# A change to a kernel

A Trainium2 kernel in raw Bass. Each change is traced through the code before it is run; then its result is given, and at the end why.

## The inputs

From the reference program:

~~~python
D_MODEL = 1024
BATCH = 1
SEQ = 1024
DEPTH = 2
GRID_W = 64
CTX_LEN = 256
EPS = 1e-6
ATTN_QBLOCK = 128
ROPE_BASE = 10000.0
MLA_HEADS = 8
MLA_Q_RANK = 384
MLA_KV_RANK = 256
MLA_NOPE = 64
MLA_ROPE = 32
MLA_V = 64
ROPE_PAIRS = MLA_ROPE // 4
MLSTM_HEADS = 4
MLSTM_DH = 128
MLSTM_CONV = 3
MLSTM_CHUNK = 64
GLA_HEADS = 4
GLA_DK = 64
GLA_DV = 128
GLA_GATE_RANK = 16
GLA_TAU = 16.0
GLA_CHUNK = 64
NA_HEADS = 8
NA_DH = 64
NA_KH = 8
NA_KW = 16
BRANCH_A = MLA_HEADS * MLA_V
BRANCH_B = MLSTM_HEADS * MLSTM_DH
BRANCH_C = GLA_HEADS * GLA_DV
BRANCH_D = NA_HEADS * NA_DH
EVEN_SPLITS = (MLA_Q_RANK, MLA_KV_RANK, MLA_ROPE, BRANCH_B, BRANCH_B, BRANCH_B, BRANCH_B, 4 * MLSTM_HEADS, BRANCH_A + BRANCH_B)
ODD_SPLITS = (GLA_HEADS * GLA_DK, GLA_HEADS * GLA_DK, BRANCH_C, 2 * GLA_GATE_RANK, BRANCH_D, BRANCH_D, BRANCH_D, BRANCH_C + BRANCH_D)
EVEN_IN = sum(EVEN_SPLITS)
ODD_IN = sum(ODD_SPLITS)
DEPTH_2 = 1
N_MEM = 256
MEM_HEADS = 4
MEM_HEAD_DIM = 128
LRU_BLOCK = 64
def setup_inputs(seed=0):
    out = dict(first_inputs(seed))
    for name, value in second_inputs(seed + 1).items():
        if name != "x":
            out[name + "_2"] = value
    return out
def setup_inputs(seed=0):
    import zlib
    import numpy as np
    out = dict(_drawn_inputs(seed))
    spreads = {}
    factors = {'l0_norm': 5.104,
     'l0_b_mod': 2.871,
     'l0_mla_q_norm': 8.0,
     'l0_mla_w_uq': 4.925,
     'l0_mla_kv_norm': 8.0,
     'l0_mlstm_conv_b': 8.0,
     'l0_mlstm_b_i': 8.0,
     'l0_mlstm_norm': 6.343,
     'l1_norm': 3.585,
     'l1_b_mod': 3.457,
     'l1_gla_norm': 7.071,
     'l1_na_rpb': 8.0,
     'g_mix_2': 2.896,
     'b_gate_2': 23.756,
     'conv_b_2': 2.951,
     'b_rg_a_2': 57.2,
     'b_rg_x_2': 54.913,
     'rel_bias_2': 8.0,
     'g_mem_2': 8.0,
     'g_mlp_2': 4.398}
    for name, (base, spread) in spreads.items():
        noise = np.random.default_rng([zlib.crc32(name.encode()), seed]).standard_normal(out[name].shape)
        drawn = base * np.exp(spread * noise) if base else spread * noise
        out[name] = __import__('jax').numpy.asarray(drawn.astype(out[name].dtype))
    for name, factor in factors.items():
        out[name] = (out[name] * factor).astype(out[name].dtype)
    return out
~~~

## The kernel

This version passes the check below. Parts that the changes do not touch are left out, as marked.

~~~python
import math
from contextlib import ExitStack
import numpy as np
import concourse.bass as bass
from concourse import mybir
F32 = mybir.dt.float32
ALU = mybir.AluOpType
ACT = mybir.ActivationFunctionType
AX = mybir.AxisListType.X
P = 128
D = 1024
KD = D // P
NCTX, NLAT = 256, 1024
T = NCTX + NLAT
# ... lines 15 to 21 stand in the diff
    whole, top = None, 0
    held, sems, kept = None, [], None
    spent, spent_by = [], None
def retire_semaphores():
    Memory.spent, Memory.spent_by = Memory.sems, Memory.held
    Memory.sems, Memory.held = [], ExitStack()
# ... lines 28 to 32 left out
    Memory.spent, Memory.spent_by = [], None
class Stage:
# ... lines 35 to 41 left out
        Memory.top = self.bottom
        return self.stack.__exit__(*e)
    def sb(self, name, shape, dt=F32):
        words = 1
        for n in shape[1:]:
            words *= n
        a = Memory.whole[0:shape[0], Memory.top:Memory.top + words]
        Memory.top += -(-words // 8) * 8
        assert Memory.top <= WORDS, (self.name, name, Memory.top)
        dims = " ".join(f"d{n}" for n in range(len(shape) - 1))
        return a.rearrange(f"p ({dims}) -> p {dims}", **{f"d{n}": w for n, w in enumerate(shape[1:])})
    def ps(self, name, shape, dt=F32):
        return self.stack.enter_context(self.nc.psum_tensor(f"{self.name}_{name}", shape, dt))
    def sem(self, name):
        self.sems.append(Memory.held.enter_context(self.nc.semaphore(f"{self.name}_{name}")))
        Memory.sems.append(self.sems[-1])
        return self.sems[-1]
    def queue_sem(self, name):
        return Memory.kept.enter_context(self.nc.semaphore(f"{self.name}_{name}"))
    def go_to(self, at):
        assert Memory.top <= at, (Memory.top, at)
        Memory.top = at
# ... lines 64 to 69 left out
        last = nc.tensor.matmul(bank[:, t:t + 1], acc[:, t * P:(t + 1) * P], ones[:, 0:1], start=True, stop=True)
# ... lines 71 to 73 left out
        last = nc.tensor.matmul(bank[:, a * P:(a + 1) * P], rcol[:, t:t + 1].broadcast_to([P, P]), ident[:], start=True, stop=True)
# ... lines 75 to 80 left out
def modulation(nc, name, io, mod, gain, U, H, rcol, ones, ident, eps, at, h_late, w_first, banks):
    NC = NB = 4
    with Stage(nc, name) as s:
# ... lines 84 to 104 left out
        h_dram = io["h"].rearrange("p (k t) -> p k t", k=KD)
# ... lines 106 to 244 left out
    at = {nc_: i for i, nc_ in enumerate(seq)}
# ... lines 246 to 261 left out
        S = s.sb("S", [P, 2, 3, 512])
        sq = s.sb("sq", [P, 2, 512])
        g, gf = s.sb("g", [P, KD]), s.sb("gf", [P, KD])
        total = s.sb("total", [P, NLAT])
        bank = lambda n: banks[:, n, :]
        kept = [[H[:, 2 * i:2 * i + 2, 0:256] for i in range(3)], [U[:, 2 * i:2 * i + 2, 0:256] for i in range(3)]]
# ... lines 268 to 543 left out
        stored = [s.sem(f"stored{b}") for b in range(2)]
# ... lines 545 to 571 left out
    def __init__(self, q, keys, vt, out, bias=None):
        self.q, self.keys, self.vt, self.out, self.bias = q, keys, vt, out, bias
# ... lines 574 to 580 left out
    tiles, CH, evc = [], [], [0]
# ... lines 582 to 594 left out
def mla_block(nc, name, U, H, io, v_dram, a_dram, n_dram, f_dram, o_dram, mod, gain, rcol, mod1, ones, ident, eps, ahead, h_late, w_first, banks):
    TILES, CH, evc = mla_stream()
    NT, NCH, NW, NE = len(TILES), len(CH), 7, 2
# ... lines 598 to 605 left out
    nkt = [TT if t >= 2 else 2 for _, t in groups]
# ... lines 607 to 610 left out
    scale = 96 ** -0.5
    with Stage(nc, name) as s:
# ... lines 613 to 617 left out
        RING, K, V = 0, 7680, 7680 + 5120
# ... lines 619 to 632 left out
        top, low, raw = part(V, 2, P), part(V + 2 * P, 2, P), part(V + 4 * P, 2, 2 * P)
# ... lines 634 to 642 left out
        S = [banks[:, 3 * a:3 * a + 3].rearrange("p b t -> p (b t)") for a in range(2)]
        TR, B7 = banks[:, 6], banks[:, 7]
        w_ready = [s.sem(f"w_ready{i}") for i in range(NW)]
        stored = [s.sem(f"stored{i}") for i in range(NE)]
# ... lines 647 to 655 left out
        scored, topped, top_tr, maxed, max_mm, max_row, lowered, exped, partial, pv, o_raw, oev = (
            s.sem(c) for c in ("scored", "topped", "top_tr", "maxed", "max_mm", "max_row", "lowered", "exped", "partial", "pv", "o_raw", "oev"))
# ... lines 658 to 1209 left out
    CH = []
# ... lines 1211 to 1219 left out
def mlstm_block(nc, name, U, H, io, v_dram, a_dram, n_dram, f_dram, o_dram, mod, mod1, gain, rcol, ones, ident, eps, ahead, ahead_at, o_out):
    DH = 128
    scale = DH ** -0.5
    TILES, CH, fill = mlstm_stream()
    NT, NCH, NW, NO = len(TILES), len(CH), 4, 8
# ... lines 1225 to 1238 left out
    orders = [list(range(TT)), [1, 0] + list(range(TT - 1, 1, -1))]
# ... lines 1240 to 1242 left out
    OUT_BANK = {"P1": 4, "P6": 4, "P7": 4, "P4": 4, "P5": 5, "P3": 5, "ctx": 6, "P2": 6}
# ... lines 1244 to 1250 left out
    with Stage(nc, name) as s:
# ... lines 1252 to 1257 left out
        mask = s.sb("mask", [P, 2, P])
# ... lines 1259 to 1270 left out
        flat = hs[:].rearrange("p h t c -> p (h t c)")
        total, osq = flat[:, 0:T], flat[:, T:T + 1024].rearrange("p (a t) -> p a t", a=2)
# ... lines 1273 to 1275 left out
        banks = s.ps("banks", [P, 8, 512])
# ... lines 1277 to 1279 left out
        kept = [Tw(4, 1), Tw(4, 2), Tw(4, 3)]
        ulat = U[:, :, NCTX:T]
        unused = U[:].rearrange("p k t -> p (k t)")
        early = v1[:].rearrange("p a t c -> p (a t c)")
# ... lines 1284 to 1294 left out
        scored, kwed, argued, exped, weighed, pv, stated, combed = (
            s.sem(c) for c in ("scored", "kwed", "argued", "exped", "weighed", "pv", "stated", "combed"))
        sgd, hmd, sqd, ssd, rooted, normed = (s.sem(c) for c in ("sgd", "hmd", "sqd", "ssd", "rooted", "normed"))
        osqd, added, ssum, rootc = (s.sem(c) for c in ("osqd", "added", "ssum", "rootc"))
        h_in = [s.sem(f"h_in{i}") for i in range(3)]
        a_in = [s.sem(f"a_in{i}") for i in range(2)]
        ysil, zsil, y_tr, ymul, ydone, omm, oadd = (s.sem(c) for c in ("ysil", "zsil", "y_tr", "ymul", "ydone", "omm", "oadd"))
# ... lines 1302 to 1733 left out
        def _(dve):
# ... lines 1735 to 1970 left out
            for q in range(NO // 2):
# ... lines 1972 to 1974 left out
                B = banks[:, OUT_BANK["ctx"], :]
# ... lines 1976 to 2022 left out
    last, prior = {}, {}
    for x in BR:
        prior[x] = last.get(branch_bank(x[1], x[2]))
        last[branch_bank(x[1], x[2])] = x
# ... lines 2027 to 2032 left out
    last, prior = {}, []
    for i, (p, c) in enumerate(OUT_SEQ):
        prior.append(last.get(bank_of(p, c)))
        last[bank_of(p, c)] = i
    return prior
def l1_chunks():
# ... lines 2039 to 2042 left out
    for n in range(0, len(tiles), 2):
        what, j = tiles[n]
        kind = "tm" if what in ("gv", "nv") else "fm"
        if what in ("gv", "gk", "nk", "nv"):
            out.append((n + 1, kind, 0, NCTX, what, j, "ctx"))
# ... lines 2048 to 2055 stand in the diff
    end_of = {0: NGA}
    for n, c in enumerate(CH):
# ... lines 2058 to 2062 left out
    pair_no = {t: p for p, t in enumerate(pairs)}
    NA = end_of[8]
# ... lines 2065 to 2070 stand in the diff
    place_of = []
    for n, c in enumerate(CH):
# ... lines 2073 to 2075 left out
    orders = [list(range(TT)), [1, 0] + list(range(TT - 1, 1, -1))]
    slots = [(ch, n, orders[chains[ch][1]][n]) for n in range(TT) for ch in range(4)]
    NS = len(slots)
    lat = [n >= 2 for _, n, _ in slots]
    early, NB = range(NA, NA + 2), NA + 2
    rest = NCH - NB
# ... lines 2082 to 2101 stand in the diff
        qz = H[:, 0:6, 0:256].rearrange("p n (h t) -> p n h t", h=2)
        att = H[:, 6:8, 0:256].rearrange("p n (h t) -> p n h t", h=2)
        Tw = lambda i, kk: H[:, 2 * i + kk // 2, NCTX + 512 * (kk % 2):NCTX + 512 * (kk % 2) + 512]
        S1 = Tw(3, 0)
        kept = [Tw(3, 1), Tw(3, 2), Tw(3, 3)]
        ulat = U[:, :, NCTX:T]
        GL = s.ps("GL", [P, 4, 512])
# ... lines 2109 to 2114 left out
        stored = [s.sem(f"stored{i}") for i in range(NE)]
        spreaded, lifted, normed = s.sem("spreaded"), s.sem("lifted"), s.sem("normed")
        gated, absed, logged, cum = (s.sem(c) for c in ("gated", "absed", "logged", "cum"))
# ... lines 2118 to 2125 stand in the diff
            if n_dve[n]:
# ... lines 2127 to 2272 left out
        def _(sp):
# ... lines 2274 to 2279 left out
            sp.dma_start(mask[:].rearrange("p a i h t -> p (a i h t)"), io["gla_mask"]).then_inc(const_in, 16)
            hv = h_dram.rearrange("p (k t) -> p k t", k=KD)
            for i in range(4):
                sp.dma_start(hv[:, 2 * i:2 * i + 2, :], H[:, 2 * i:2 * i + 2, NCTX:T]).then_inc(h_out[i], 16)
            for n in range(NCH):
                for j in range(NT - NW):
                    if end_of[j] == n + 1:
# ... lines 2287 to 2292 stand in the diff
        def _(pool):
# ... lines 2294 to 2314 left out
        def _(pe):
            def gates(p):
# ... lines 2317 to 2323 left out
                nc.tensor.matmul(GL[:, p % 4, 0:n], wg[:, d * 256 + hp * P:d * 256 + (hp + 1) * P], ga[:, o:o + n],
                                 start=True, stop=True).then_inc(gated, 1)
            def scores(i):
                ch, n, c = slots[i]
                pe.wait_ge(prep, i + 1)
# ... lines 2329 to 2338 stand in the diff
                hp, d = chains[ch]
                OU = GL[:, 2 + i % 2, :]
# ... lines 2341 to 2351 left out
            for c, (o, wd) in enumerate(thirds()):
                spread(nc, GL[:, c], rcol, ident, range(o // P, (o + wd) // P)).then_inc(spreaded, 1)
# ... lines 2354 to 2370 left out
        def _(act):
            def soft(p):
# ... lines 2373 to 2377 left out
                nc.scalar.activation(t1[:, p % 2, 0:n], GL[:, p % 4, 0:n], ACT.Abs, bias=bg[:, hp, d:d + 1]).then_inc(absed, 1)
# ... lines 2379 to 2381 left out
                nc.scalar.activation(t1[:, p % 2, 0:n], t1[:, p % 2, 0:n], ACT.Ln, bias=1.0).then_inc(logged, 1)
            def decays(i):
                ch, n, c = slots[i]
                hp, d = chains[ch]
                act.wait_ge(argd, i + 1)
                if i >= 2:
                    act.wait_ge(prep, i - 1)
                e, a = ex[:, i % 2, :], ar[:, i % 2, :]
                bc = b[:, ch, c * P:(c + 1) * P]
                end = c * P + (P - 1 if d == 0 else 0)
                nc.scalar.activation(dl[:, ch, n:n + 1], b[:, ch, end:end + 1], ACT.Exp, scale=1.0 / 16)
# ... lines 2393 to 2401 stand in the diff
                    act.wait_ge(lifted, KD * c + k + 1)
                    for a, n, v in halves_of(o, wd):
                        last = nc.scalar.activation(U[:, k, a:a + n], U[:, k, a:a + n], ACT.Identity, bias=mod1[:, k, v:v + 1])
# ... lines 2405 to 2426 left out
        def _(dve):
# ... lines 2428 to 2439 left out
            def arguments(i):
                ch, n, c = slots[i]
                d = chains[ch][1]
                if i >= 2:
# ... lines 2444 to 2464 stand in the diff
                kc = k[:, hp, c * P:(c + 1) * P]
                e = ex[:, i % 2, :]
                dve.wait_ge(exped, i + 1)
# ... lines 2468 to 2470 left out
                if not lat[i]:
                    last.then_inc(prep, 1)
                    return
                nc.vector.tensor_tensor(e[:, 128:256], e[:, 128:256], kc, ALU.mult)
                if i >= 3:
# ... lines 2476 to 2503 stand in the diff
                hp, d = chains[ch]
                OU = GL[:, 2 + i % 2, :]
                dve.wait_ge(pv, i + 1)
                if lat[i]:
                    dst = osum[:, 2 * hp:2 * hp + 2, (c - 2) * P:(c - 1) * P]
# ... lines 2509 to 2549 left out
            for n in range(NA):
                add(dve, n)
                if n >= NGA:
                    while done < len(pieces) * (n - NGA + 1) // (NA - NGA):
# ... lines 2554 to 2561 stand in the diff
            for n in early:
                add(dve, n)
# ... lines 2564 to 2575 left out
            state(NS - 1)
# ... lines 2577 to 2586 stand in the diff
    def strided(r, b, n, dil):
        return slice(r + dil * P * b, r + dil * P * b + dil * (P * n - 1) + 1, dil)
# ... lines 2589 to 2595 left out
def l2_stream():
# ... lines 2597 to 2602 left out
    CH, first, end, whole, cost, pairs = [], {}, {}, {}, [0.0], []
# ... lines 2604 to 2622 left out
    CH[1], CH[2] = CH[2], CH[1]
# ... lines 2624 to 2627 left out
    fill, at = [], len(head)
# ... lines 2629 to 2634 left out
def latent_block(nc, name, U, H, io, gates_dram, od_dram, dt_dram, rep_dram, h_dram, y_dram, rcol, ones, ident, eps, ahead, banks, from_na, w_at, squares, last_gate, gf, gx):
    TILES, CH, first_of, end_of, whole_at, fill, pairs = l2_stream()
# ... lines 2637 to 2640 left out
    NW, NE = 4, 3
# ... lines 2642 to 2645 left out
    ev_of = {n: i for i, n in enumerate(gate_chunks)}
# ... lines 2647 to 2656 left out
    scale = 64 ** -0.5
    mscale = P ** -0.5
    SUMUP = (50, 55)
    with Stage(nc, name) as s:
        yl = s.sb("yl", [P, 6, NLAT])
        ylf = yl[:].rearrange("p a t -> p (a t)")
        kept = [ylf[:, 512 * i:512 * i + 512] for i in range(3)]
# ... lines 2664 to 2678 left out
        ODD, EVEN, BIAS, LATE = 0, 6144, 12288, 12288 + 2560
# ... lines 2680 to 2682 left out
        bias, bias2 = part(BIAS, 8, 256), part(BIAS + 2048, 4, P)
# ... lines 2684 to 2687 left out
        prT = s.sb("prT", [P, 2, 512])
# ... lines 2689 to 2705 left out
        prod, S, TR, O = banks[:, 0:2], banks[:, 2:4], banks[:, 4:6], banks[:, 6:8]
# ... lines 2707 to 2711 left out
        stored = [s.sem(f"stored{i}") for i in range(NE)]
# ... lines 2713 to 2720 left out
        scored, maxed, exped, normed, trans, copied, pv, oev = (
            s.sem(c) for c in ("scored", "maxed", "exped", "normed", "trans", "copied", "pv", "oev"))
        hot_in, dt_out, rep_out, bias_in, o_in = (s.queue_sem(c) for c in ("hot_in", "dt_out", "rep_out", "bias_in", "o_in"))
        total = prT[:].rearrange("p a t -> p (a t)")
        osqd, added, ssum, rootc, rinvd = (s.sem(c) for c in ("osqd", "added", "ssum", "rootc", "rinvd"))
# ... lines 2726 to 3833 left out
NA_FIRST = {0: (0, 0), 1: (0, 2), 2: (0, 4), 3: (8, 12), 4: (8, 14)}
# ... lines 3835 to 3841 stand in the diff
    wide = [640 if NA_UNITS[u][2] == 2 else 512 for _, u in slots]
    keys = [NCTX + n for n in wide]
    nkt = [n // P for n in keys]
    nb = [(2 * n + 3) // 4 for n in nkt]
# ... lines 3846 to 3850 left out
    by_act = [sum(on_act[:n]) for n in range(len(batch) + 1)]
    by_dve = [n - by_act[n] for n in range(len(batch) + 1)]
    NO, GATE0 = 8, 8
    with Stage(nc, name) as s:
# ... lines 3855 to 3861 stand in the diff
        gl, gm = s.sb("gl", [P, 4]), s.sb("gm", [P, KD])
        gcol, rc = s.sb("gcol", [P, 32]), s.sb("rc", [P, 4, 8])
        mx, nm, sums, inv = (s.sb(c, [P, 4]) for c in ("mx", "nm", "sums", "inv"))
# ... lines 3865 to 3874 stand in the diff
        total = flat[:, 0:2048].rearrange("p (a t) -> p a t", a=2)
        sq = early[:, 0:2048].rearrange("p (a i t) -> p a i t", a=2, i=2)
        msq = early[:, 3584:3584 + 2048].rearrange("p (k t) -> p k t", k=KD)
# ... lines 3878 to 3884 left out
        S = [banks[:, 2 * h:2 * h + 2].rearrange("p b t -> p (b t)") for h in range(2)]
        gl_in, gf_in, zn_in, mem_in = (s.sem(c) for c in ("gl_in", "gf_in", "zn_in", "mem_in"))
        zg_in, zn_first = s.sem("zg_in"), s.sem("zn_first")
        mid_in, edge_in = ([s.sem(f"{c}{i}") for i in range(2)] for c in ("mid_in", "edge_in"))
        kv_in, v_in = ([s.sem(f"{c}{i}") for i in range(2)] for c in ("kv_in", "v_in"))
        w_ready = [s.sem(f"w_ready{i}") for i in range(4)]
        osqd, osum1, grooted, ginv, zsil, zn_up, ygla = (
            s.sem(c) for c in ("osqd", "osum1", "grooted", "ginv", "zsil", "zn_up", "ygla"))
        cleared = s.sem("cleared")
        scored, biased, maxed, exped, trans, cp_act, cp_dve, inverted, pv, oev = (
            s.sem(c) for c in ("scored", "biased", "maxed", "exped", "trans", "cp_act", "cp_dve", "inverted", "pv", "oev"))
        omm, oadd, sqd, added, ssum, rooted, msqd, msum, mrooted, minv, mspread = (
# ... lines 3897 to 3906 left out
        def _(sp):
            def load_keys(p):
                sp.dma_start(q[:, p % 2, :], nq_dram[p * P:(p + 1) * P, :]).then_inc(kv_in[p % 2], 16)
                sp.dma_start(k[:, p % 2, :], nk_dram[p * P:(p + 1) * P, :]).then_inc(kv_in[p % 2], 16)
            def load_values(p):
                sp.dma_start(v[:, p % 2], nv_dram.rearrange("(j p) c -> p j c", p=P)[:, :, p * P:(p + 1) * P]).then_inc(v_in[p % 2], 16)
# ... lines 3913 to 3923 left out
            def border(e):
# ... lines 3925 to 3927 left out
                for h in range(2):
                    for rr in range(2):
# ... lines 3930 to 3941 stand in the diff
            sp.dma_start(gl[:], io["l1_gla_norm"]).then_inc(gl_in, 16)
            for j in range(4):
                sp.dma_start(zg[j], z_dram[j * P:(j + 1) * P, NCTX:T]).then_inc(zg_in, 16)
            for j in range(1, 4):
                sp.dma_start(zn[:, j, :], z_dram[(4 + j) * P:(5 + j) * P, NCTX:T]).then_inc(zn_in, 16)
            load_keys(1)
            load_values(1)
            sp.dma_start(gf, io["final_norm"]).then_inc(gf_in, 16)
            sp.dma_start(gm[:], io["g_mem"]).then_inc(gf_in, 16)
            sp.dma_start(gx, io["g_mix"]).then_inc(gf_in, 16)
# ... lines 3952 to 4036 left out
        def _(pe):
# ... lines 4038 to 4051 stand in the diff
                pieces = [(0, 0, 256), (256, a, 256), (512, a + 256, wide[i] - 256)]
                for o, c, n in pieces:
                    for h in range(2):
                        r = slice(64 * h, 64 * h + 64)
# ... lines 4056 to 4058 left out
            def turn(i, which):
                for b in which:
                    m = first_b[i] + b
                    tiles = [(x // nkt[i], x % nkt[i]) for x in range(4 * b, min(4 * b + 4, 2 * nkt[i]))]
                    pe.wait_ge(exped, 2 * i + tiles[-1][0] + 1)
# ... lines 4064 to 4068 left out
            def weigh(i):
                p, u = slots[i]
                s0 = NA_UNITS[u][1]
                vt = [0, 1] + [2 + s0 // 2 + t for t in range(wide[i] // P)]
# ... lines 4073 to 4076 left out
                    pe.wait_ge(v_in[p % 2], 16 * (p // 2 + 1))
# ... lines 4078 to 4113 stand in the diff
                    for kk in range(KD):
                        last = nc.tensor.matmul(banks[:, 4, c:c + 1], msq[:, kk, c * P:(c + 1) * P], ones[:, 0:1],
# ... lines 4116 to 4179 left out
        def _(act):
            def soft(i):
                for h in range(2):
                    act.wait_ge(maxed, 2 * i + h + 1)
                    c = 2 * (i % 2) + h
                    if i >= 2 and h == 0:
                        act.wait_ge(inverted, i - 1)
                    nc.scalar.activation(pr[:, i % 2, h, 0:keys[i]], pr[:, i % 2, h, 0:keys[i]], ACT.Exp, bias=nm[:, c:c + 1], scale=1.0,
                                         accum_out=sums[:, c:c + 1]).then_inc(exped, 1)
            def copy(i):
                for b in range(nb[i]):
# ... lines 4191 to 4196 left out
                    n = min(4, 2 * nkt[i] - 4 * b)
# ... lines 4198 to 4208 stand in the diff
            for i in range(NS):
# ... lines 4210 to 4212 left out
                if i == 1:
                    act.wait_ge(zg_in, 64)
                    for j in range(4):
                        last = nc.scalar.activation(zg[j], zg[j], ACT.Silu)
                    last.then_inc(zsil, 1)
                if i == 4:
                    act.wait_ge(zn_in, 48)
# ... lines 4220 to 4225 stand in the diff
                nc.scalar.activation(msq, mem, ACT.Square).then_inc(msqd, 1)
            def memory_root():
                act.wait_ge(msum, 1)
                nc.scalar.activation(rc[:, 3, 0:2], banks[:, 4, 0:2], ACT.Sqrt, bias=eps, scale=1.0 / D).then_inc(mrooted, 1)
            act.wait_ge(gf_in, 48)
            memory_square()
            for f, i in enumerate(OUT_ENDS[:-1]):
# ... lines 4233 to 4244 left out
                if OUT_SEQ[i] == (2, "P4"):
                    act.wait_ge(ssum, 1)
                    nc.scalar.activation(rc[:, 0, 0:4], banks[:, 6, 0:4], ACT.Sqrt, bias=eps, scale=1.0 / D).then_inc(rooted, 1)
# ... lines 4248 to 4250 left out
        def _(dve):
# ... lines 4252 to 4280 left out
            def inverse(i):
# ... lines 4282 to 4285 left out
                nc.vector.reciprocal(inv[:, c:c + 2], sums[:, c:c + 2]).then_inc(inverted, 1)
            def outputs(i):
                p, u = slots[i]
                dve.wait_ge(pv, i + 1)
                if u == 0 and p < 2:
                    dve.wait_ge(zn_up, p + 1)
                uu = NA_UNITS[u][0]
                to, B = zn[:, p, uu * P:(uu + 1) * P], banks[:, 6 + i % 2]
                nc.vector.tensor_tensor(to, B[:, P:2 * P], to, ALU.mult)
                if 0 <= i - GATE0 < 16:
                    j, o = divmod(2 * (i - GATE0), 8)
                    dve.wait_ge(ygla, j + 1)
# ... lines 4298 to 4300 left out
                nc.vector.tensor_tensor(to, B[:, 0:P], to, ALU.mult).then_inc(oev, 1)
            dve.wait_ge(cleared, 3)
            for i in range(-2, NS + 1):
                if i + 2 < NS:
# ... lines 4305 to 4311 stand in the diff
                if 0 <= i + 1 < NS:
                    copy(i + 1)
                    inverse(i + 1)
            def memory_inverse():
# ... lines 4316 to 4329 left out
            def mix_end():
                nc.vector.tensor_tensor(xt3[3], zn[:, 3, 512:1024], osum[:, 3, 512:1024], ALU.subtract).then_inc(mixed_end, 1)
                dve.drain()
                nc.vector.tensor_tensor(xt2[3], xt3[3], osum[:, 3, 0:512], ALU.add).then_inc(mixed_end, 1)
                dve.drain()
                nc.vector.tensor_tensor(xt4[3], zn[:, 3, 0:512], xt2[3], ALU.subtract).then_inc(mixed_end, 1)
# ... lines 4336 to 4381 left out
def lower_layers(nc, io, scratch, H, U, rcol, ones, ident, eps, to_lat, lat_w, gf, gx):
    with Stage(nc, "lower") as s:
        mod, mod1, gain = s.sb("mod", [P, 3 * KD, 2]), s.sb("mod1", [P, 3 * KD, 2]), s.sb("gain", [P, KD, 2])
        h_late, w_first = [s.sem(f"h_late{i}") for i in range(3)], [s.sem(f"w_first{i}") for i in range(4)]
        first = ExitStack()
        banks = first.enter_context(nc.psum_tensor("mla_banks", [P, 8, 512], F32))
        modulation(nc, "mod0", io, mod, gain, U, H, rcol, ones[:], ident[:], eps[:], 7680, h_late, w_first, banks)
        mv, ma, mn, mf, ao = scratch("mv", [T, 512]), scratch("ma", [8, T]), scratch("mn", [8, T]), scratch("mf", [8, T]), scratch("ao", [512, T])
        ahead, ahead_at = [s.sem(f"ahead{i}") for i in range(2)], Memory.top + KV_WEIGHTS
# ... lines 4391 to 4393 left out
        mlstm_block(nc, "mls", U, H, io, mv, ma, mn, mf, ao, mod, mod1, gain, rcol, ones, ident, eps[:], ahead, ahead_at, o_out)
        nqd, nkd, nvd, zd = scratch("nq", [512, NLAT]), scratch("nk", [512, T]), scratch("nv", [T, 512]), scratch("z1", [D, T])
        with Stage(nc, "odd") as s1:
            osum = s1.sb("osum", [P, 4, NLAT])
# ... lines 4398 to 4408 stand in the diff
        return nc.dram_tensor(f"scratch_{name}", list(shape), F32, kind="Internal").ap()
    Memory.held, Memory.kept, Memory.sems, Memory.top = ExitStack(), ExitStack(), [], 0
    with Memory.kept, nc.sbuf_tensor("sbuf", [P, WORDS], F32) as whole, \
            Stage(nc, "keep") as s:
        Memory.whole = whole
        H = s.sb("H", [P, KD, T])
        U = s.sb("U", [P, KD, T])
        ones, ident, eps = s.sb("ones", [P, P]), s.sb("ident", [P, P]), s.sb("eps", [P, 1])
        rcol = s.sb("rcol", [P, 16])
        gf, gx = s.sb("gf", [P, KD])[:], s.sb("gx", [P, KD])[:]
        lat_w = Memory.top + LAT_WEIGHTS
        to_lat = Memory.kept.enter_context(nc.semaphore("to_lat"))
        banks, squares, last_gate = lower_layers(nc, io, scratch, H, U, rcol, ones, ident, eps, to_lat, lat_w, gf, gx)
        free_spent()
        retire_semaphores()
        ahead, ahead_at = s.sem("ahead"), lat_w
# ... lines 4425 to 4432 left out
def tile_fm(w, mult=2):
# ... lines 4434 to 4541 left out
    io = {n[3:]: nc.dram_tensor(n, list(v.shape), mybir.dt.from_np(v.dtype), kind="ExternalInput").ap()
          for n, v in arrays.items()}
# ... lines 4544 to 4547 left out
~~~

## The check

Each version is built for the chip and then run in the instruction-level simulator with its race detector on. The run must end, and the outputs must be finite and agree with the reference within bounds. A version can fail by a data race, a semaphore race, a deadlock, NaN or inf, wrong values, a read of memory that it has not written, or a refusal by the build. The simulator fills memory that was never written with NaN and refuses most reads of bytes that still belong to an earlier tile.

## Change 1, to the kernel above

~~~diff
--- before.py
+++ after.py
@@ -15,7 +15,7 @@
 TT = T // P
 EPS = 1e-6
 NEG = -1e30
-WORDS = 51200
+WORDS = 53200
 LAT_WEIGHTS = 6256
 KV_WEIGHTS = 7680 + 5120 + 2560 + 1280 + 6400 + 3072
 class Memory:
@@ -2048,8 +2048,11 @@
         for c in TURNS:
             out.append((n + 1, kind, NCTX, 512, what, j, c))
     return out
+QB, QW = 4, P // 4
+EQ = 384 + QB * QB
 NA_SCALE = 64 ** -0.5
-def gla_layer(nc, name, U, H, io, nq_dram, nk_dram, nv_dram, z_dram, h_dram, osum, mod1, gain, rcol, ident):
+NA_KEYS = 10240
+def gla_layer(nc, name, U, H, io, nq_dram, nk_dram, nv_dram, z_dram, h_dram, osum, mod1, gain, rcol, ident, first_in):
     CH = l1_chunks()
     first_of = {c[0]: n for n, c in reversed(list(enumerate(CH)))}
     NCH, NGA = len(CH), 3
@@ -2065,6 +2068,7 @@
     NW, NE = 3, 2
     to_dram = [n for n, c in enumerate(CH) if c[4] in ("nk", "nq", "nv", "z") and (c[6] == "ctx" or c[6] in GIVES)]
     ev_of = {n: i for i, n in enumerate(to_dram)}
+    first_z = min(n for n in to_dram if CH[n][4] == "z")
     by_dve = [c[6] in ADDS for c in CH]
     n_dve = [sum(by_dve[:n]) for n in range(NCH + 1)]
     n_act = [n - n_dve[n] for n in range(NCH + 1)]
@@ -2082,20 +2086,24 @@
     fill = [range(NB + k * rest // NS, NB + (k + 1) * rest // NS) for k in range(NS)]
     pieces = [(ch, o, w) for ch in range(4) for o, w in chunks(0, T)]
     with Stage(nc, name) as s:
+        next_keys = Memory.top + NA_KEYS
         q, k = s.sb("q", [P, 2, NLAT]), s.sb("k", [P, 2, T])
         v = s.sb("v", [P, TT, 512])
         place = osum.rearrange("p h t -> p (h t)")
         ga, wg = place[0:32, 0:T], place[0:32, T:T + 512]
         t1, t2 = (place[:, o:o + 1024].rearrange("p (a t) -> p a t", a=2) for o in (T + 512, T + 1536))
         bg = s.sb("bg", [P, 2, 2])
+        dl = s.sb("dl", [P, 4, TT])
+        kd = s.sb("kd", [P, 2, P])
+        s.go_to(next_keys)
+        first_keys = s.sb("first_keys", [P, NLAT + T])
         keep = s.sb("keep", [P, 2, 512])
-        mask = s.sb("mask", [P, 2, 8, 2, 16])
+        mask = s.sb("mask", [P, 2, QB, 2, QW])
         b = s.sb("b", [P, 4, T])
-        dl = s.sb("dl", [P, 4, TT])
-        ar = s.sb("ar", [P, 2, 448])
-        ex = s.sb("ex", [P, 2, 704])
-        kd, kdT = s.sb("kd", [P, 2, P]), s.sb("kdT", [P, 2, P])
-        ks = s.sb("ks", [P, 2, 8, P])
+        ar = s.sb("ar", [P, 2, 384 + QB * QB])
+        ex = s.sb("ex", [P, 2, 640 + QB * QB])
+        kdT = s.sb("kdT", [P, 2, P])
+        ks = s.sb("ks", [P, 2, QB, P])
         S = s.sb("S", [P, 4, P])
         w = s.sb("w", [P, NW, D])
         ev = s.sb("ev", [P, NE, 512])
@@ -2118,8 +2126,6 @@
         argd, exped, prep, scored, atted, pv, stated = (
             s.sem(c) for c in ("argd", "exped", "prep", "scored", "atted", "pv_done", "stated"))
         block = s.block()
-        def seen(d, blk):
-            return slice(0, 16 * (blk + 1)) if d == 0 else slice((0, 64, 96)[(blk >= 4) + (blk >= 6)], P)
         def evicted(eng, n):
             if n_act[n]:
                 eng.wait_ge(act_out, n_act[n])
@@ -2287,6 +2293,11 @@
                         load_w(sp, j + NW)
                 if n in ev_of:
                     store(sp, n)
+                if n == first_z:
+                    for e in range(NE):
+                        sp.wait_ge(stored[e], 16 * sum(1 for m, i in ev_of.items() if m < n and i % NE == e))
+                    sp.dma_start(first_keys[:, 0:NLAT], nq_dram[0:P, :]).then_inc(first_in, 16)
+                    sp.dma_start(first_keys[:, NLAT:], nk_dram[0:P, :]).then_inc(first_in, 16)
             for e in range(NE):
                 sp.wait_ge(stored[e], 16 * sum(1 for i in ev_of.values() if i % NE == e))
         @block.gpsimd
@@ -2329,10 +2340,9 @@
                 if i >= 2:
                     pe.wait_ge(atted, i - 1)
                 if lat[i]:
-                    for blk in range(8):
-                        r = seen(i % 2, blk)
-                        nc.tensor.matmul(GL[r, i % 2, 32 * blk:32 * blk + 32], ks[:, i % 2, blk, r],
-                                         qz[:, i % 3, :, 16 * blk:16 * blk + 16], start=True, stop=True)
+                    for blk in range(QB):
+                        nc.tensor.matmul(GL[:, i % 2, 2 * QW * blk:2 * QW * (blk + 1)], ks[:, i % 2, blk, :],
+                                         qz[:, i % 3, :, QW * blk:QW * (blk + 1)], start=True, stop=True)
                 nc.tensor.transpose(GL[:, i % 2, 256:384], kd[:, i % 2, :], ident[:]).then_inc(scored, 1)
             def outputs(i):
                 ch, n, c = slots[i]
@@ -2393,9 +2403,9 @@
                 if not lat[i]:
                     nc.scalar.activation(e[:, 256:384], a[:, 256:384], ACT.Exp, scale=1.0 / 16).then_inc(exped, 1)
                     return
-                nc.scalar.activation(e[:, 448:576], a[:, 0:128], ACT.Exp, scale=-1.0 / 16)
-                nc.scalar.activation(e[:, 576:704], bc, ACT.Exp, scale=1.0 / 16)
-                nc.scalar.activation(e[:, 0:448], a, ACT.Exp, scale=1.0 / 16).then_inc(exped, 1)
+                nc.scalar.activation(e[:, EQ:EQ + 128], a[:, 0:128], ACT.Exp, scale=-1.0 / 16)
+                nc.scalar.activation(e[:, EQ + 128:EQ + 256], bc, ACT.Exp, scale=1.0 / 16)
+                nc.scalar.activation(e[:, 0:EQ], a, ACT.Exp, scale=1.0 / 16).then_inc(exped, 1)
             def shift(c):
                 o, wd = thirds()[c]
                 for k in range(KD):
@@ -2444,21 +2454,22 @@
                     dve.wait_ge(exped, i - 1)
                 a = ar[:, i % 2, :]
                 bc = b[:, ch, c * P:(c + 1) * P]
-                bb = bc.rearrange("p (i t) -> p i t", t=16)
+                bb = bc.rearrange("p (i t) -> p i t", t=QW)
                 end = P - 1 if d == 0 else 0
                 last = nc.vector.tensor_tensor(a[:, 256:384], bc[:, end:end + 1].broadcast_to([P, P]), bc, ALU.subtract)
                 if not lat[i]:
                     last.then_inc(argd, 1)
                     return
-                te = 15 if d == 0 else 0
-                for o, t in ((0, 8), (128, te)):
-                    nc.vector.tensor_tensor(a[:, o:o + 128].rearrange("p (i t) -> p i t", t=16),
-                                            bb[:, :, t:t + 1].broadcast_to([P, 8, 16]), bb, ALU.subtract)
-                nc.vector.tensor_tensor(a[:, 384:448].rearrange("p (i j) -> p i j", j=8), bb[:, :, 8:9].broadcast_to([P, 8, 8]),
-                                        bb[:, :, te].rearrange("p (o j) -> p o j", o=1).broadcast_to([P, 8, 8]), ALU.subtract)
-                dve.drain()
-                nc.vector.tensor_scalar(a[:, 0:128], a[:, 0:128], 1360.0, -1360.0, ALU.min, ALU.max)
-                nc.vector.tensor_scalar(a[:, 384:448], a[:, 384:448], 0.0, None, ALU.min).then_inc(argd, 1)
+                te = QW - 1 if d == 0 else 0
+                for o, t in ((0, QW // 2), (128, te)):
+                    nc.vector.tensor_tensor(a[:, o:o + 128].rearrange("p (i t) -> p i t", t=QW),
+                                            bb[:, :, t:t + 1].broadcast_to([P, QB, QW]), bb, ALU.subtract)
+                nc.vector.tensor_tensor(a[:, 384:EQ].rearrange("p (i j) -> p i j", j=QB),
+                                        bb[:, :, QW // 2:QW // 2 + 1].broadcast_to([P, QB, QB]),
+                                        bb[:, :, te].rearrange("p (o j) -> p o j", o=1).broadcast_to([P, QB, QB]), ALU.subtract)
+                dve.drain()
+                nc.vector.tensor_scalar(a[:, 0:128], a[:, 0:128], 680.0, -680.0, ALU.min, ALU.max)
+                nc.vector.tensor_scalar(a[:, 384:EQ], a[:, 384:EQ], 0.0, None, ALU.min).then_inc(argd, 1)
             def keys(i):
                 ch, n, c = slots[i]
                 hp = chains[ch][0]
@@ -2476,28 +2487,28 @@
                     dve.wait_ge(pv, i - 2)
                 for h in range(2):
                     r = slice(64 * h, 64 * h + 64)
-                    for at, o in ((0, 448), (3, 576)):
+                    for at, o in ((0, EQ), (3, EQ + 128)):
                         nc.vector.scalar_tensor_tensor(out=qz[r, at + i % 3, h, :], in0=q[r, hp, (c - 2) * P:(c - 1) * P],
                                                        scalar=64 ** -0.5, in1=e[r, o:o + 128], op0=ALU.mult, op1=ALU.mult)
                 dve.drain()
                 kk = ks[:, i % 2]
-                nc.vector.tensor_tensor(kk.rearrange("p i (j t) -> p i j t", t=16),
-                                        e[:, 128:256].rearrange("p (o j t) -> p o j t", o=1, t=16).broadcast_to([P, 8, 8, 16]),
-                                        e[:, 384:448].rearrange("p (i j o) -> p i j o", i=8, o=1).broadcast_to([P, 8, 8, 16]),
+                nc.vector.tensor_tensor(kk.rearrange("p i (j t) -> p i j t", t=QW),
+                                        e[:, 128:256].rearrange("p (o j t) -> p o j t", o=1, t=QW).broadcast_to([P, QB, QB, QW]),
+                                        e[:, 384:EQ].rearrange("p (i j o) -> p i j o", i=QB, o=1).broadcast_to([P, QB, QB, QW]),
                                         ALU.mult)
                 dve.drain()
                 flat = kk.rearrange("p i s -> p (i s)")
-                diag = bass.AP(flat.tensor, flat.offset, [flat.ap[0], [P + 16, 8], [1, 16]])
-                nc.vector.tensor_tensor(diag, e[:, 0:128].rearrange("p (i t) -> p i t", t=16),
-                                        kc.rearrange("p (i t) -> p i t", t=16), ALU.mult).then_inc(prep, 1)
+                diag = bass.AP(flat.tensor, flat.offset, [flat.ap[0], [P + QW, QB], [1, QW]])
+                nc.vector.tensor_tensor(diag, e[:, 0:128].rearrange("p (i t) -> p i t", t=QW),
+                                        kc.rearrange("p (i t) -> p i t", t=QW), ALU.mult).then_inc(prep, 1)
             def weights(i):
                 d = chains[slots[i][0]][1]
                 dve.wait_ge(scored, i + 1)
                 if i >= 2:
                     dve.wait_ge(pv, i - 1)
                 if lat[i]:
-                    nc.vector.tensor_tensor(att[:, i % 2].rearrange("p h (i t) -> p i h t", t=16),
-                                            GL[:, i % 2, 0:256].rearrange("p (i h t) -> p i h t", h=2, t=16), mask[:, d], ALU.mult)
+                    nc.vector.tensor_tensor(att[:, i % 2].rearrange("p h (i t) -> p i h t", t=QW),
+                                            GL[:, i % 2, 0:256].rearrange("p (i h t) -> p i h t", h=2, t=QW), mask[:, d], ALU.mult)
                 nc.vector.tensor_copy(kdT[:, i % 2, :], GL[:, i % 2, 256:384]).then_inc(atted, 1)
             def state(i):
                 ch, n, c = slots[i]
@@ -2554,8 +2565,6 @@
                         cumulate(done)
                         done += 1
             dve.drain()
-            for d in range(2):
-                nc.vector.memset(GL[:, d, 0:256], 0.0)
             for i in range(3):
                 arguments(i)
             evicted(dve, NA)
@@ -2577,10 +2586,10 @@
 def gla_consts():
     t = np.arange(512)
     keep = np.stack([t % P != 0, t % P != P - 1]).astype(np.float32)
-    i, sx, tt = np.arange(8), np.arange(P), np.arange(16)
-    pos = i[:, None] * 16 + tt[None, :]
+    i, sx, tt = np.arange(QB), np.arange(P), np.arange(QW)
+    pos = i[:, None] * QW + tt[None, :]
     m = np.stack([sx[:, None, None] <= pos, sx[:, None, None] >= pos], 1)
-    m = np.broadcast_to(m[:, :, :, None, :], (P, 2, 8, 2, 16)).astype(np.float32)
+    m = np.broadcast_to(m[:, :, :, None, :], (P, 2, QB, 2, QW)).astype(np.float32)
     one = np.ones((P, 1), np.float32)
     return one * keep.reshape(1, -1), np.ascontiguousarray(m).reshape(P, -1)
 def l2_units():
@@ -3835,7 +3844,7 @@
 def na_rows(s0, r):
     ws = min(max(r - 4, 0), 8)
     return ws - s0, ws - r + 7
-def na_block(nc, name, U, H, io, nq_dram, nk_dram, nv_dram, z_dram, h_dram, osum, mod1, rcol, ones, ident, eps, banks, ahead, ahead_at, gf, gx):
+def na_block(nc, name, U, H, io, nq_dram, nk_dram, nv_dram, z_dram, h_dram, osum, mod1, rcol, ones, ident, eps, banks, ahead, ahead_at, gf, gx, first_in):
     NU = len(NA_UNITS)
     slots = [(p, u) for p in range(4) for u in range(NU)]
     NS = len(slots)
@@ -3855,7 +3864,7 @@
         at = Memory.top
         assert at + 2048 <= ahead_at and ahead_at + 4 * D <= at + 7168
         w_next = [Memory.whole[0:P, ahead_at + i * D:ahead_at + (i + 1) * D] for i in range(4)]
-        early = s.sb("early", [P, 10240])
+        early = s.sb("early", [P, NA_KEYS])
         kv = s.sb("kv", [P, 2, 3584])
         mids = s.sb("mids", [P, 2, 2, 896])
         zn = s.sb("zn", [P, 4, NLAT])
@@ -3865,10 +3874,10 @@
         pr = early[:, 0:3584].rearrange("p (i h t) -> p i h t", i=2, h=2)
         prT = early[:, 3584:7168].rearrange("p (i t q) -> p i t q", i=2, q=P)
         edge = early[:, 7168:10240].rearrange("p (e h t) -> p e h t", e=2, h=2)
-        osq = early[:, 4096:6144].rearrange("p (a t) -> p a t", a=2)
+        osq = [early[:, 3584 + j * NLAT:3584 + (j + 1) * NLAT] for j in range(3)] + [U[:, 5, NCTX:T]]
         q, k = kv[:, :, 0:NLAT], kv[:, :, NLAT:NLAT + T]
         v = kv[:, :, NLAT + T:].rearrange("p i (j c) -> p i j c", c=P)
-        zg = [U[:, 4 + j, NCTX:T] for j in range(4)]
+        zg = [U[:, j, NCTX:T] for j in range(4)]
         w = [kv[:, j // 3, j % 3 * D:(j % 3 + 1) * D] for j in range(6)] + [early[:, 7168 + j * D:7168 + (j + 1) * D] for j in range(2)]
         mem = U[:, :, 0:NCTX]
         flat = mids[:].rearrange("p a h t -> p (a h t)")
@@ -3930,12 +3939,11 @@
                         load_bias(edge[:, e % 2, h, :], 2 * p + h, NA_UNITS[u][2], rr, edge_in[e % 2])
             def load_w(j):
                 sp.dma_start(w[j], io["l1_w_out"][j * P:(j + 1) * P, :]).then_inc(w_ready[min(j, 3)], 16)
-            load_keys(0)
+            sp.dma_start(zn[:, 0, :], z_dram[4 * P:5 * P, NCTX:T]).then_inc(zn_first, 16)
             sp.wait_ge(cleared, 1)
             middle(0)
             border(0)
             load_values(0)
-            sp.dma_start(zn[:, 0, :], z_dram[4 * P:5 * P, NCTX:T]).then_inc(zn_first, 16)
             border(1)
             sp.wait_ge(cleared, 2)
             middle(1)
@@ -4038,14 +4046,16 @@
             def gla_sums(j):
                 pe.wait_ge(osqd, j + 1)
                 for t in range(8):
-                    last = nc.tensor.matmul(banks[:, 7, 8 * j + t:8 * j + t + 1], osq[:, j % 2, t * P:(t + 1) * P], ones[:, 0:1],
+                    last = nc.tensor.matmul(banks[:, 7, 256 + 8 * j + t:257 + 8 * j + t], osq[j][:, t * P:(t + 1) * P], ones[:, 0:1],
                                             start=True, stop=True)
                 last.then_inc(osum1, 1)
             def scores(i):
                 p, u = slots[i]
                 uu, s0, _ = NA_UNITS[u]
-                if u == 0:
-                    pe.wait_ge(kv_in[p % 2], 32 * (p // 2 + 1))
+                if u == 0 and p == 0:
+                    pe.wait_ge(first_in, 32)
+                elif u == 0:
+                    pe.wait_ge(kv_in[p % 2], 32 * ((p + 1) // 2))
                 if i:
                     pe.wait_ge(biased, 2 * i)
                 a = NCTX + 64 * s0
@@ -4078,36 +4088,36 @@
                 if i >= 2:
                     pe.wait_ge(oev, i - 1)
                 B = banks[:, 6 + i % 2]
-                for t in range(nkt[i]):
-                    for h in range(2):
-                        nc.tensor.matmul(B[64 * h:64 * h + 64, 0:P], v[:, p % 2, vt[t], 64 * h:64 * h + 64],
-                                         prT[:, i % 2, h * nkt[i] + t, :], start=t == 0, stop=t == nkt[i] - 1)
-                pe.wait_ge(inverted, i + 1)
                 if 0 <= i - GATE0 < 16:
                     pe.wait_ge(ginv, 1)
                     for t in range(2):
                         c = 2 * (i - GATE0) + t
                         nc.tensor.matmul(B[:, (2 + t) * P:(3 + t) * P], gcol[:, c:c + 1].broadcast_to([P, P]), ident[:],
                                          start=True, stop=True)
+                for t in range(nkt[i]):
+                    for h in range(2):
+                        nc.tensor.matmul(B[64 * h:64 * h + 64, 0:P], v[:, p % 2, vt[t], 64 * h:64 * h + 64],
+                                         prT[:, i % 2, h * nkt[i] + t, :], start=t == 0, stop=t == nkt[i] - 1)
+                pe.wait_ge(inverted, i + 1)
                 for h in range(2):
                     c = 2 * (i % 2) + h
                     last = nc.tensor.matmul(B[64 * h:64 * h + 64, P:2 * P], inv[:, c:c + 1].broadcast_to([P, 64]), ident[:],
                                             start=True, stop=True)
                 last.then_inc(pv, 1)
-            gla_sums(0)
-            gla_sums(1)
             for i in range(-2, NS + 1):
                 if i + 2 < NS:
                     scores(i + 2)
+                if i == -2:
+                    gla_sums(0)
+                    gla_sums(1)
                 if 0 <= i < NS:
                     turn(i, range(2, nb[i]))
-                if i == -2:
-                    gla_sums(2)
-                    gla_sums(3)
                 if i >= 1:
                     weigh(i - 1)
                 if 0 <= i + 1 < NS:
                     turn(i + 1, range(2))
+                if i in (-1, 0):
+                    gla_sums(3 + i)
             def memory_sums():
                 pe.wait_ge(msqd, 1)
                 for c in range(2):
@@ -4198,11 +4208,7 @@
                     nc.scalar.activation(prT[:, i % 2, 4 * b:4 * b + n, :], banks[:, 4 + m % 2, 0:n * P].rearrange("p (a c) -> p a c", c=P),
                                          ACT.Copy).then_inc(cp_act, 1)
             for j in range(4):
-                if j >= 2:
-                    act.wait_ge(osum1, j - 1)
-                nc.scalar.activation(osq[:, j % 2, :], osum[:, j, :], ACT.Square).then_inc(osqd, 1)
-            act.wait_ge(osum1, 4)
-            nc.scalar.activation(gcol[:], banks[:, 7, 0:32], ACT.Sqrt, bias=eps, scale=1.0 / P).then_inc(grooted, 1)
+                nc.scalar.activation(osq[j], osum[:, j, :], ACT.Square).then_inc(osqd, 1)
             act.wait_ge(zn_first, 16)
             nc.scalar.activation(zn[:, 0, :], zn[:, 0, :], ACT.Silu).then_inc(zn_up, 1)
             soft(0)
@@ -4220,6 +4226,8 @@
                     for j in range(1, 4):
                         last = nc.scalar.activation(zn[:, j, :], zn[:, j, :], ACT.Silu)
                     last.then_inc(zn_up, 1)
+                    act.wait_ge(osum1, 4)
+                    nc.scalar.activation(gcol[:], banks[:, 7, 256:288], ACT.Sqrt, bias=eps, scale=1.0 / P).then_inc(grooted, 1)
             def memory_square():
                 act.wait_ge(mem_in, 16)
                 act.wait_ge(pv, NS)
@@ -4305,7 +4313,7 @@
                     bias_max(i + 2)
                 if i >= 1:
                     outputs(i - 1)
-                if i == 1:
+                if i == GATE0 - 1:
                     dve.wait_ge(gl_in, 16)
                     dve.wait_ge(grooted, 1)
                     nc.vector.reciprocal(gcol[:], gcol[:]).then_inc(ginv, 1)
@@ -4398,11 +4406,12 @@
             free_spent()
             retire_semaphores()
             h1 = scratch("h1", [P, KD * NLAT])
-            gla_layer(nc, "gla", U, H, io, nqd, nkd, nvd, zd, h1, osum[:], mod1, gain, rcol, ident)
+            first_in = Memory.kept.enter_context(nc.semaphore("first_in"))
+            gla_layer(nc, "gla", U, H, io, nqd, nkd, nvd, zd, h1, osum[:], mod1, gain, rcol, ident, first_in)
             free_spent()
             retire_semaphores()
             banks = Memory.kept.enter_context(nc.psum_tensor("upper_banks", [P, 8, 512], F32))
-            squares = na_block(nc, "na", U, H, io, nqd, nkd, nvd, zd, h1, osum[:], mod1, rcol, ones, ident, eps[:], banks, to_lat, lat_w, gf, gx)
+            squares = na_block(nc, "na", U, H, io, nqd, nkd, nvd, zd, h1, osum[:], mod1, rcol, ones, ident, eps[:], banks, to_lat, lat_w, gf, gx, first_in)
             return banks, squares, mod1[:, 3 * KD - 1, 0:1]
 def program(nc, io, stop=None):
     def scratch(name, shape):
~~~

### Trace

1. The hunks in order.
 - `WORDS` goes from 51200 to 53200.
 - `QB, QW = 4, 32`, `EQ = 400`, `NA_KEYS = 10240`; `gla_layer` gains `first_in`.
 - `first_z` is added.
 - The GLA layout: `dl` and `kd` move, `go_to(next_keys)`, `first_keys`, and smaller `ar`, `ex`, `ks`.
 - `seen` is removed.
 - SP loads the first keys at `first_z`.
 - The score matmuls, ACT exps and DVE arguments, keys and weights use blocks of 32; the GL memset goes.
 - `gla_consts` is reshaped.
 - NA: `osq` becomes four buffers, `zg` is U tiles 0-3, and `load_keys(0)` is gone.
 - `gla_sums` moves to bank 7 columns 256-287 and to a later place. The gate matmuls in `weigh` come first.
 - ACT's Sqrt of those sums moves to i == 4, and the reciprocal to i == 7.
 - `first_in` is created.

2. Space, in words. Resident: H and U 20480, ones and ident 256, eps 8, rcol 16, gf and gx 16, making 20776. mod, mod1 and gain add 112 and osum 4096, so GLA starts at 24984. q, k, v, bg, dl, kd: 2048+2560+5120+8+40+256 = 10032, at most 10240, so `go_to` holds. After `first_keys` the offset is 12544; keep 1024, mask 512, b 5120, ar 800, ex 1312, kdT 256, ks 1024, S 512, w 3072 and ev 1024 bring it to 27200. The top is 52184 of 53200. In bytes, 53200*4 = 212800, against 224-16 KiB (the Trainium skill's SBUF page gives about 208 KiB usable). It fits on the printed allocations.

3. Does `first_keys` land where NA reads? NA has `at = Memory.top` = 24984, then `early` of NA_KEYS words, then `kv`. So `kv[:, 0, 0:2304]` starts at 35224, equal to `next_keys`. q takes 0:1024 and k takes 1024:2304, the same split as the two DMAs. The addresses agree.

4. Semaphores of that load. SP has just issued `store(sp, first_z)`, then waits `stored[e]` for stores with m < n. Could the new store's increments fill the wait on its own slot? Reusing an ev slot needs the previous store on it complete before the eviction, which precedes the new store; the evictor's wait is in omitted lines. Given it, that threshold was already met. The other slot has no later store issued. `first_in` receives two increments of 16, and PE waits 32, the total. `kv_in`: p=1 gives 32 on index 1, p=2 gives 32 on index 0, p=3 gives 64 on index 1; `32 * ((p + 1) // 2)` gives 32, 32, 64. The tile order in `l1_chunks` is omitted, so that nq and nk rows 0:128 precede the first z rests on unseen lines.

5. GLA blocks. A score matmul writes 64 columns, blk 0 at 0:64 and blk 3 at 192:256, from `qz[:, i%3, :, 32*blk:32*blk+32]`, which is [128, 2, 32]. Every row is now written, so the removed memset leaves no unwritten PSUM. Its ordering role: PE waits `prep`, which DVE posts after its cumulations, so the gates' use of GL is already behind. `ar` is 400 wide. `ex` is 656 = EQ+256. `diag` steps 160, four runs of 32, with last element 3*160+31 = 511, inside ks's 512. The mask is [P,2,4,2,32], still 512 words.

6. Numerics. Unseen future blocks get exp(min(0, .)) times exp(end - b), bounded by 1. Within a block the exponent is at most 680/16 = 42.5, so a masked product is about e^85 = 8e36 before k and q, finite. The clamp limits unmasked terms only with very strong decay over about 16 steps. No fault shows.

7. `osq` over `prT`. osq0..2 occupy early 3584:6656; prT slot 0 is 3584:5376 and slot 1 is 5376:7168. PE runs `gla_sums(0)` and `(1)` at i=-2, before `turn(0)` at i=-1. `gla_sums(2)` runs at the end of i=-1, before `turn(1)` at i=0. Copies into prT follow transposes, and matmuls complete in program order, so these reads precede the overwrites. osq3 is U tile 5, and zg no longer covers it. Other uses of U tiles 0-3 in this block are in omitted lines.

8. Bank 7. Sums go to columns 256-287; `weigh(i)` for odd i writes `banks[:, 7]` columns 0:256, and from i=9 columns 256:512. Do the sums survive? `weigh(1)` and `weigh(3)` use start=True, which clears bits and not data, and their columns are below 256. The values survive until ACT reads.

9. Is ACT's new Sqrt ordered against other engines on bank 7? It stands at ACT's i == 4, after `wait_ge(osum1, 4)` and `wait_ge(zn_in, 48)`, neither of which speaks of `weigh`. PE at loop i=4 does `turn(4, ...)`, then `weigh(3)` into bank 7, waiting `oev` >= 2 and slot 3's copies and inverse. All these can be met before ACT's Sqrt. DVE at i=4 then runs `outputs(3)`, reading bank 7 after `pv` >= 4.

10. Could earlier ACT work carry the order? `soft(5)` waits `maxed`, set by `bias_max(5)` at DVE i=3 before `outputs(2)`, and `inverted` >= 4, set by `inverse(3)` at DVE i=2. A copy of slot 4 reuses prT slot 0, whose last reader is `weigh(2)`, so the reuse needs only `pv` >= 3; that wait is in omitted lines. Nothing printed makes ACT wait for `pv` 4 or `oev` 4, and `weigh(3)` does not wait for `grooted`. The old Sqrt stood before `soft(0)`, which ordered every `weigh` behind it.

11. Does disjoint columns excuse it? The Trainium skill's PSUM page says two engines in one bank and quadrant at once collide, whether or not they touch the same bytes, read against read included. `weigh(3)` covers all four quadrants, as does ACT's read. In likely timing the three Silus of 1024 columns delay the Sqrt past `weigh(3)`, but no semaphore says so.

12. The remaining moves: `ginv` comes from DVE at i=7 and is needed by `weigh(8)`, with `grooted` from ACT's i=4, so no cycle appears. The layout, counts and block algebra close. The leading forecast is a bank 7 conflict between ACT's moved Sqrt and `weigh(3)` or `outputs(3)`. The doubt is whether the detector counts disjoint columns that are only unordered.

Verdict before the run: it fails with a data race (chance of passing: 42 in 100).

### Result

The version failed with a data race.

~~~text
PsumBankConflict: PSUM bank conflict (core 0): PE WRITE(upper_banks) and the earlier Activation READ(upper_banks) both use PSUM bank 7, partitions 0-31, and nothing orders them: the earlier instruction is Activation instruction #946 and engine PE is only synchronized with Activation instructions through #940.
Prior Instruction I-16555 : ACT Activation wait:S[na_osum1]>=4 out=[dt.float32@sbuf_set+50088:[[53200, 128], [1, 32]]] in=[dt.float32@upper_banks_set+3840:[[4096, 128], [1, 32]], dt.float32@sbuf_set+20736:[[53200, 128], [1, 1]], 0.0078125, 0] func=ActivationFunctionType.Sqrt  update:S[na_grooted]++1
Current Instruction I-14972 :  PE Matmult wait:S[na_oev]>=2 out=[dt.float32@upper_banks_set+3584:[[4096, 64], [1, 128]]] in=[dt.float32@sbuf_set+30360:[[53200, 128], [1, 128]], dt.float32@sbuf_set+37528:[[53200, 128], [1, 64]]] start_tensor_calc=True stop_tensor_calc=False tile_size=(128, 64) tile_position=(0, 0) 
~~~

## Trying a fix

Steps 9 to 11 found it. Activation #946 is the `gcol` Sqrt reading bank 7; the PE `Matmult` waiting `na_oev` >= 2 is `weigh(3)`, synchronized only through #940. The repair puts `grooted` before that first bank 7 write; `outputs(3)` then follows through `pv`.

~~~diff
--- before.py
+++ after.py
@@ -4089,4 +4089,6 @@
                     pe.wait_ge(oev, i - 1)
                 B = banks[:, 6 + i % 2]
+                if i == 3:
+                    pe.wait_ge(grooted, 1)
                 if 0 <= i - GATE0 < 16:
                     pe.wait_ge(ginv, 1)
~~~

`weigh(3)` can no longer write bank 7 before the Sqrt has read it, and every later write follows in PE order. The new risk is a cycle: ACT likely finishes `soft(5)` and `copy(4)` before the Sqrt. Those need `scores(5)`, `turn(4)` and `weigh(2)`, all ahead of the new wait on PE, so none should form. Hidden uses of U tiles 0-3 and 5, and the clamp at 680, remain untested beyond this point. Chance of passing: 82 in 100.

The patched version passed the check.

The pass confirms that `grooted` ahead of `weigh(3)` closes the conflict and that no cycle forms; the patched version was not run on a chip. It cures the fault and gives up the overlap of PE's `weigh(3)` with ACT's `zn_in` wait and Silus; the Sqrt could stand before them with the new wait kept, which was not run. "that first bank 7 write" is loose: `weigh(1)` writes bank 7 earlier, and `weigh(3)` is the first unordered one. The place of `soft(5)` and `copy(4)` was guessed at left-out lines.

## Why change 1 failed

Two engines that use one PSUM bank and quadrant need an order between them, even at disjoint columns; the Trainium skill's PSUM page gives the collision rule. Before the change the Sqrt stood ahead of `soft(0)`, so every `weigh` followed it through ACT's order and `exped`. A chip is therefore exposed; an actual overlap there is not run.

The trace in hindsight. The forecast was right, and steps 9 to 11 decided it. One guess in step 11 went the other way: "the three Silus of 1024 columns delay the Sqrt past `weigh(3)`", whereas the message calls the Activation read the earlier instruction. `outputs(3)`, the second suspect, is not named; in the patched version it follows the Sqrt through `weigh(3)` and `pv`. The doubt of step 12 is settled: disjoint columns do not excuse the pair. Steps 4, 7 and 10 leaned on left-out lines; the pass clears the load order and the `osq` reuse for the check. The sums of step 2 recount correctly.

To carry over. When a PSUM read is moved later in an engine's stream, list the orders its old place gave to other engines' uses of that bank and quadrant, and check that each such access is still ordered before or after the read, disjoint columns included.
